# A change to a kernel

A Trainium2 kernel in raw Bass. Each change is traced through the code before it is run; then its result is given, and at the end why.

## The inputs

From the reference program:

~~~python
D_MODEL = 2048
BATCH = 1
SEQ = 256
DEPTH = 4
N_MIXERS = 3
ROPE_THETA = 10000.0
EPS = 1e-6
NEG = -1e30
DA_QK_DIM = 128
DA_V_DIM = 2 * DA_QK_DIM
DA_HEADS = D_MODEL // DA_V_DIM
DA_WIDTH = DA_HEADS * DA_V_DIM
DA_QBLOCK = 128
DA_IN = 2 * DA_HEADS * DA_QK_DIM * 2 + DA_WIDTH + DA_WIDTH
SW_HEAD_DIM = 64
SW_Q_HEADS = D_MODEL // SW_HEAD_DIM
SW_KV_HEADS = SW_Q_HEADS // 8
SW_GROUP = SW_Q_HEADS // SW_KV_HEADS
SW_WIDTH = SW_Q_HEADS * SW_HEAD_DIM
WINDOW = 128
SW_IN = SW_WIDTH + 2 * SW_KV_HEADS * SW_HEAD_DIM + SW_WIDTH
ML_HEADS = 8
ML_V_DIM = D_MODEL // ML_HEADS
ML_QK_DIM = ML_V_DIM // 2
ML_WIDTH = ML_HEADS * ML_V_DIM
ML_CHUNK = 64
ML_IN = 2 * ML_HEADS * ML_QK_DIM + ML_WIDTH + ML_WIDTH + 2 * ML_HEADS + ML_WIDTH
N_A = (DEPTH + 2) // 3
N_B = (DEPTH + 1) // 3
N_C = DEPTH // 3
kernel_name = "hybrid_diffattn_swa_sink_mlstm_gated"
_drawn_inputs = setup_inputs
def setup_inputs(seed: int = 0) -> dict:
    key = jax.random.key(seed)
    ks = jax.random.split(key, 16)
    f32 = jnp.float32
    nrm = lambda k, shape, s: jax.random.normal(k, shape, f32) * s
    x = jax.random.normal(ks[0], (BATCH, SEQ, D_MODEL), f32)
    positions = jnp.broadcast_to(jnp.arange(SEQ, dtype=jnp.int32), (BATCH, SEQ))
    norm_g = 1.0 + nrm(ks[1], (DEPTH, D_MODEL), 0.02)
    final_g = 1.0 + nrm(ks[2], (D_MODEL,), 0.02)
    da_w_in = nrm(ks[3], (N_A, D_MODEL, DA_IN), D_MODEL ** -0.5)
    da_w_out = nrm(ks[4], (N_A, DA_WIDTH, D_MODEL), DA_WIDTH ** -0.5)
    da_lambda = nrm(ks[5], (N_A, 4, DA_QK_DIM), 0.1)
    da_subln_g = 1.0 + nrm(ks[6], (N_A, DA_V_DIM), 0.02)
    sw_w_in = nrm(ks[7], (N_B, D_MODEL, SW_IN), D_MODEL ** -0.5)
    sw_w_out = nrm(ks[8], (N_B, SW_WIDTH, D_MODEL), SW_WIDTH ** -0.5)
    sw_sinks = nrm(ks[9], (N_B, SW_Q_HEADS), 0.5)
    ml_w_in = nrm(ks[10], (N_C, D_MODEL, ML_IN), D_MODEL ** -0.5)
    ib = nrm(ks[11], (N_C, ML_HEADS), 0.1)
    fb = 3.0 + nrm(ks[12], (N_C, ML_HEADS), 0.5)
    ml_b_gates = jnp.concatenate([ib, fb], axis=-1)
    ml_w_out = nrm(ks[13], (N_C, ML_WIDTH, D_MODEL), ML_WIDTH ** -0.5)
    ml_norm_g = 1.0 + nrm(ks[14], (N_C, ML_V_DIM), 0.02)
    return {"x": x, "positions": positions, "norm_g": norm_g, "final_g": final_g,
            "da_w_in": da_w_in, "da_w_out": da_w_out, "da_lambda": da_lambda, "da_subln_g": da_subln_g,
            "sw_w_in": sw_w_in, "sw_w_out": sw_w_out, "sw_sinks": sw_sinks,
            "ml_w_in": ml_w_in, "ml_b_gates": ml_b_gates, "ml_w_out": ml_w_out, "ml_norm_g": ml_norm_g}
def setup_inputs(seed=0):
    import zlib
    import numpy as np
    out = dict(_drawn_inputs(seed))
    spreads = {}
    factors = {'final_g': 2.766, 'da_subln_g': 4.482, 'sw_sinks': 5.723, 'ml_norm_g': 8.0}
    for name, (base, spread) in spreads.items():
        noise = np.random.default_rng([zlib.crc32(name.encode()), seed]).standard_normal(out[name].shape)
        drawn = base * np.exp(spread * noise) if base else spread * noise
        out[name] = __import__('jax').numpy.asarray(drawn.astype(out[name].dtype))
    for name, factor in factors.items():
        out[name] = (out[name] * factor).astype(out[name].dtype)
    return out
~~~

## The kernel

This version passes the check below. Parts that the changes do not touch are left out, as marked.

~~~python
import math
from contextlib import ExitStack
import numpy as np
import concourse.bass as bass
from concourse import mybir
P = 128
F32 = mybir.dt.float32
F32R = mybir.dt.float32r
I32 = mybir.dt.int32
ALU = mybir.AluOpType
ACT = mybir.ActivationFunctionType
AX_X = mybir.AxisListType.X
D = 2048
S = 256
T = S // P
KC = D // P
JW = 512
PAIRS = KC // 2
RING = 8
LAG = 4
# ... lines 21 to 25 left out
LAYERS = [("da", 0), ("sw", 0), ("ml", 0), ("da", 1)]
NL = len(LAYERS)
# ... lines 28 to 31 left out
BLK = 3 * P
# ... lines 33 to 35 left out
DA = dict(q_evac=11, q_T=10, q_copy=14, k_evac=19, k_T=18, k_copy=22, v_evac=27,
# ... lines 37 to 45 left out
COUNTS = {
    "tp_0":      ((0, 0, 4), (0, 4, 4), (0, 6, 4), (2, 3, 4)),
    "tp_1":      ((0, 0, 4), (0, 4, 4), (0, 6, 4), (3, 3, 4)),
    "sc_0":      ((0, 0, 0), (0, 3, 0), (0, 8, 0), (2, 2, 0)),
    "sc_1":      ((2, 0, 0), (0, 3, 0), (0, 5, 0), (2, 2, 0)),
    "t_hi":      ((0, 0, 16), (0, 4, 16), (0, 2, 16), (0, 4, 16)),
    "x_sq":      ((0, 0, 8), (0, 0, 8), (0, 0, 8), (0, 0, 8)),
    "roped":     ((0, 0, 0), (0, 4, 0), (2, 2, 0), (0, 0, 0)),
    "k_staged":  ((0, 0, 0), (0, 0, 0), (0, 1, 0), (0, 0, 0)),
    "v_staged":  ((0, 0, 0), (0, 0, 0), (0, 1, 0), (0, 0, 0)),
# ... lines 56 to 61 stand in the diff
    "g_scaled":  ((0, 0, 0), (0, 0, 0), (0, 2, 0), (0, 0, 0)),
    "ot_done":   ((0, 0, 0), (0, 0, 0), (0, 2, 0), (0, 0, 0)),
    "p_whole":   ((0, 0, 0), (0, 0, 0), (0, 0, 0), (0, 2, 0)),
    "p_lo":      ((0, 0, 0), (0, 0, 0), (0, 0, 0), (0, 2, 0)),
# ... lines 66 to 76 left out
def _bases():
    kinds = ["start"] + [k for k, _ in LAYERS]
    out = {}
    for name, by_kind in COUNTS.items():
        at, n = {}, 0
        for l, kind in enumerate(kinds):
# ... lines 83 to 92 left out
def in_iter(l, name, i, n):
    head, per, _ = _counts(l, name)
    return i * per + (BASE[name][l] + head + n)
# ... lines 96 to 100 left out
    for kind, _ in LAYERS:
# ... lines 102 to 111 left out
def emptied(l, j, i=0):
# ... lines 113 to 115 left out
    step = 2 * sum(w == who for w in EMPTIED_BY[LOOP0[l]:LOOP0[l] + per]) if in_loop else 0
    return who, i * step + 2 * sum(w == who for w in EMPTIED_BY[:j + 1])
class Own:
    def __init__(self, eng, sem):
        self.eng, self.sem, self.n, self.more = eng, sem, 0, 0
    def step(self, instruction):
        instruction.then_inc(self.sem, 1)
        self.n += 1
    def wait(self):
        self.eng.wait_ge(self.sem, self.more + self.n)
    def enter(self, i, per):
        self.at, self.per = self.n, per
        self.more = (i - 1) * per
    def leave(self):
        assert self.n - self.at == self.per, (self.n - self.at, self.per)
# ... lines 131 to 137 stand in the diff
    def __init__(self, l, phase, i, idx):
        self.l, self.kind, self.phase, self.i, self.idx = l, LAYERS[l][0], phase, i, idx
        self.period = PAIRS * ITER_JOBS[self.kind]
        self.first = isinstance(i, int)
        self.start = l == 0 and phase == "iter" and self.first
    def due(self, when):
        if self.phase == "iter" and when == self.idx:
            return self.i
        if self.phase == "iter" and when == self.idx + self.period and not self.first:
            return self.i - 1
        if self.phase == "out" and when == self.idx + self.period:
            return ITERS - 1
        return None
# ... lines 151 to 155 left out
def walk(eng, l, pair, own=None, who=None):
    kind = LAYERS[l][0]
# ... lines 158 to 174 left out
def build(nc, x, positions, norm_g, final_g, da_w_in, da_w_out, da_lambda, da_subln_g, sw_w_in, sw_w_out,
          sw_sinks, ml_w_in, ml_b_gates, ml_w_out, ml_norm_g, freqs, out):
    ctx = ExitStack()
    with ctx:
        def sb(name, shape, dt=F32):
            return ctx.enter_context(nc.sbuf_tensor(name, shape, dt))
        def sem(name):
            return ctx.enter_context(nc.semaphore(name))
# ... lines 183 to 187 left out
        qs, gs = (sb(n, [P, T, JW]) for n in ("qs", "gs"))
# ... lines 189 to 196 left out
        scr = sb("scr", [P, 8, BLK])
        scr_flat = scr[:].rearrange("p a b -> p (a b)")
# ... lines 199 to 204 left out
        mask_causal, mask_da, mask_sw = masks[:, P:2 * P], masks[:, 0:2 * P], masks[:, 2 * P:4 * P]
# ... lines 206 to 217 left out
        row_max, neg_max_t = sb("row_max", [P, 8, T]), sb("neg_max_t", [P, 8, T])
# ... lines 219 to 230 left out
        F_t = sb("F_t", [P, 3, 8])
        rcol = sb("rcol", [P, 3, 8])
        PAD = 64
        m_end = sb("m_end", [8, 1])
# ... lines 235 to 249 stand in the diff
                            for own, other in ((p_hi, v_hi), (p_lo, v_lo)))
        v_both = v_hi[:, 2 * BLK:2 * BLK + 2 * P].rearrange("p (t n) -> p t n", t=T)
        th_rows = th[:].rearrange("p t (c n) -> p (t c) n", c=2)
# ... lines 253 to 261 stand in the diff
        gate_rows = th[0:32, 0, 0:S]
        def bank(name):
            return ctx.enter_context(nc.psum_tensor(name, [P, 512], F32))
        acc = [[bank(f"acc{b}{t}") for t in range(T)] for b in range(2)]
        tp = [bank(f"tp{b}") for b in range(2)]
        sc = [bank(f"sc{b}") for b in range(2)]
        def ml_values(h, t):
            return (sc if t == 0 else tp)[h][:, 0:VW]
# ... lines 270 to 274 left out
        full = {n: sem(n + "_full") for n in ("tp_0", "tp_1", "sc_0", "sc_1")}
        free = {n: sem(n + "_free") for n in ("tp_0", "tp_1", "sc_0", "sc_1")}
        sig = {n: sem(n) for n in COUNTS if n not in full}
# ... lines 278 to 280 left out
        scores_seen = sem("scores_seen")
# ... lines 282 to 292 left out
        def scale_col(l, c2):
            kind, j = LAYERS[l]
            at = NL * KC + {"da": 2 * j, "ml": 4}.get(kind, 0) + c2
            return None if kind == "sw" else gcol[:, at:at + 1]
        @block.sync
        def _(sp):
            def load_x(n):
                cols = slice(JW * n, JW * n + JW)
                sp.dma_start(xres[:, :, cols], x[0, :, cols].rearrange("(t p) n -> p t n", p=P)).then_inc(x_in[n], 16)
# ... lines 302 to 314 left out
            def load_x0(c):
                cols = slice(S * c, S * c + S)
                sp.dma_start(xres[:, :, cols], x[0, :, cols].rearrange("(t p) n -> p t n", p=P)).then_inc(x0_in[c], 16)
# ... lines 318 to 385 left out
        def _(pool):
            own = Own(pool, pool_own)
            def select(ap, compare, fill, base, step, channel):
                pool.affine_select(out=ap, in_=ap, compare_op=compare, fill=fill, base=base,
                                   pattern=[[step, P]], channel_multiplier=channel).then_inc(consts, 1)
            own.step(pool.memset(ident[:], 0.0))
            own.wait()
# ... lines 393 to 401 left out
            own.wait()
# ... lines 403 to 407 left out
            def inverse_root(to, ms, ss, width):
                n = ms.shape[1]
                own.step(pool.tensor_tensor(ms, ss, inv_width[width][:, 0:n], ALU.mult))
                own.wait()
                own.step(pool.tensor_tensor(ms, ms, eps_t[:, 0:n], ALU.add))
                own.wait()
                return pool.tensor_tensor(to, ms, half_pow[:, 0:n], ALU.pow)
            for l in range(NL):
# ... lines 416 to 418 left out
                pool.tensor_scalar(rstd_half[:], rstd[:], 0.5, 0.0, ALU.mult, ALU.add).then_inc(rstd_ready, 1)
# ... lines 420 to 441 left out
        def _(act):
# ... lines 443 to 447 left out
            def start_up(idx):
# ... lines 449 to 459 left out
                if idx == 30:
                    act.wait_ge(wg_in, 16)
                    act.activation(wg_hi, wg_raw[:], ACT.Copy).then_inc(tables, 1)
# ... lines 463 to 485 left out
            def x_half_turned_hi(l, n, b):
                at = KC * (l + 1) + 4 * n + 2 * b
                cols = [gcol[:, at + c2:at + c2 + 1] for c2 in range(2)]
# ... lines 489 to 491 left out
            act.activation(junk_x[:, 0:1], ident[:, 0:1], ACT.Copy).then_inc(act_started, 1)
            act.wait_ge(free["sc_1"], 1)
# ... lines 494 to 497 left out
            def evac(l, J, i, b, dst, heads=None):
                act.wait_ge(pairs_done, PAIRS * (J + 1))
                act.wait_ge(rstd_ready, 2 * l + 2)
                for t in range(T):
# ... lines 502 to 504 left out
                    act.activation(dst[:, t], src, ACT.Copy, scale=rstd[:, t:t + 1]).then_inc(act_emptied, 1)
            def v_evac(l, J, i, b, dst, heads=None):
                act.wait_ge(pairs_done, PAIRS * (J + 1))
                act.wait_ge(rstd_ready, 2 * l + 2)
                for t in range(T):
# ... lines 510 to 512 left out
                    act.activation(dst[:, t], src, ACT.Copy, scale=rstd[:, t:t + 1]).then_inc(sig["v_hi"], 1)
# ... lines 514 to 518 left out
            def take(dst, name, b_ap, index):
                act.wait_ge(full[name], index + 1)
                act.activation(dst, b_ap, ACT.Copy).then_inc(free[name], 1)
            def exps(l, i, m, slot):
                scale = (128 if LAYERS[l][0] == "da" else 64) ** -0.5
                act.wait_ge(sig["neg_max"], in_iter(l, "neg_max", i, m + 1))
                for t in range(T):
                    cols = slice(0, P) if t == 0 else slice(P, BLK)
                    act.activation(scr[:, slot, cols], scr[:, slot, cols], ACT.Exp, bias=neg_max_t[:, slot, t:t + 1],
                                   scale=scale, accum_out=exp_sum[:, slot, t:t + 1]).then_inc(sig["exp_done"], 1)
            def squares(l, i, h, scale=None):
                ml = LAYERS[l][0] == "ml"
                act.wait_ge(full[f"sc_{h}"], in_iter(l, f"sc_{h}", i, 2 if ml else 3))
                if ml:
                    act.wait_ge(full[f"tp_{h}"], in_iter(l, f"tp_{h}", i, 2))
                for t in range(T):
# ... lines 535 to 537 left out
                    act.activation(junk_o[:], ml_values(h, t)[:, 0:S] if ml else sc[h][:, S * t:S * t + S], ACT.Square,
# ... lines 539 to 542 left out
                          index, [scale_col(l, 0), scale_col(l, 1)])
            def side_da(w, l):
                def job(i, j):
                    return LOOP0[l] + 4 * i + j
                par = LOOP0[l] % 2
# ... lines 548 to 558 stand in the diff
                    if (i := w.due(DA["softmax"] + m)) is not None:
                        exps(l, i, m, m)
                for h in range(2):
                    if (i := w.due(DA["p_copy"][h])) is not None:
                        act.wait_ge(full[f"tp_{h}"], in_iter(l, f"tp_{h}", i, 3))
                        act.activation(p_hi[:, h, :], tp[h][:, 0:BLK], ACT.Copy).then_inc(sig["p_hi"], 1)
                for h in range(2):
                    if (i := w.due(DA["ssq"][h])) is not None:
                        squares(l, i, h)
                if (i := w.due(DA["g_tanh"])) is not None:
                    tanh_half(l, job(i, 3), i, 1 - par, th)
                if (i := w.due(DA["o_split"])) is not None:
                    for b in range(2):
                        o_turned_hi(l, i, b, in_iter(l, f"tp_{b}", i, 3))
            def side_sw(w, l):
# ... lines 574 to 576 left out
                if (i := w.due(SW["v_stage"])) is not None:
                    wait_emptied(act, l, JOB0[l])
                    act.wait_ge(full["sc_1"], in_iter(l, "sc_1", i, 0))
                    act.activation(v_both[:, :, 0:64], ks[:, :, bass.ds(64 * i + S, 64)], ACT.Copy).then_inc(sig["v_hi"], 1)
                if (i := w.due(SW["q_evac"])) is not None:
# ... lines 582 to 588 stand in the diff
                        for a in range(2):
                            act.activation(q_part(True, b, a), q_turned(b, a), ACT.Copy).then_inc(sig["split_hi"], 1)
                for h in range(8):
                    if (i := w.due(SW["softmax"] + h)) is not None:
                        exps(l, i, h, h)
                    if (i := w.due(SW["p_copy"] + h)) is not None:
                        b, g = h % 2, h // 2
                        if b == 0:
                            act.wait_ge(full["sc_1"], in_iter(l, "sc_1", i, g))
                        act.wait_ge(full[f"tp_{b}"], in_iter(l, f"tp_{b}", i, 2 + g))
                        act.activation(sw_p_hi[g % 2][:, b, :], tp[b][:, 0:BLK], ACT.Copy).then_inc(sig["p_hi"], 1)
# ... lines 600 to 608 left out
            def side_sw_first(w, l):
                for g in range(4):
                    if (i := w.due(SW["o_sum"][g])) is not None:
                        act.wait_ge(full["sc_1"], in_iter(l, "sc_1", i, 2 + g))
                        if g or not isinstance(i, int) or i:
                            act.wait_ge(free["sc_1"], in_iter(l, "sc_1", i, 1 + g))
# ... lines 615 to 622 left out
            def side_ml(w, l):
# ... lines 624 to 626 left out
                if w.phase == "iter" and w.first:
# ... lines 628 to 639 left out
                    if w.idx == 17:
                        act.wait_ge(full["tp_1"], in_head(l, "tp_1", 3))
                        act.activation(exp_nm[:], tp[1][:, 0:16].rearrange("p (t h) -> p t h", t=T), ACT.Exp, scale=-1.0)\
                           .then_inc(free["tp_1"], 1)
# ... lines 644 to 651 left out
                for h in range(2):
                    if (i := w.due(ML["decay"][h])) is not None:
                        act.wait_ge(sig["decay_arg"], in_iter(l, "decay_arg", i, h + 1))
                        act.activation(scr[:, h, :], scr[:, h, :], ACT.Exp, scale=-1.0).then_inc(sig["exp_done"], 1)
                for h in range(2):
                    if (i := w.due(ML["weigh"][h])) is not None:
                        act.wait_ge(sig["p_whole"], in_iter(l, "p_whole", i, h + 1))
                        act.activation(p_hi[:, h, :], scr[:, 2 + h, :], ACT.Copy).then_inc(sig["p_hi"], 1)
# ... lines 660 to 676 left out
            def pair(w, j0, i, j, p):
# ... lines 678 to 693 left out
                act.activation(w_hi[:, q:q + 2, :], raw[:, q:q + 2, :], ACT.Copy).then_inc(hi_ready, 1)
# ... lines 695 to 701 left out
            for t in range(T):
                act.wait_ge(rstd_ready, 2 * NL + t + 1)
                for n in (1, 2):
                    part = xres[:, t, JW * n:JW * n + JW]
                    act.activation(part, part, ACT.Copy, scale=rstd[:, t:t + 1]).then_inc(y_act, 1)
# ... lines 707 to 709 left out
        def _(pe):
# ... lines 711 to 739 left out
            def three(out_ap, k_hi, k_lo, m_hi, m_lo, start, stop):
                pe.matmul(out_ap, k_hi, m_hi, start=start, stop=False)
                pe.matmul(out_ap, k_hi, m_lo, start=False, stop=False)
                return pe.matmul(out_ap, k_lo, m_hi, start=False, stop=stop)
# ... lines 744 to 748 left out
            def mixed(h, index):
# ... lines 750 to 752 left out
                _, last = weighted(sc[h][:, 0:S], sc[h][:, S:2 * S], h, va, vb)
                last.then_inc(full[name], 1)
            def side_da(w, l):
                if (i := w.due(DA["q_T"])) is not None:
                    pe.wait_ge(sig["roped"], in_iter(l, "roped", i, 2))
                    turn_eight(lambda t: qs[:, t, :], [in_iter(l, f"tp_{b}", i, 0) for b in range(2)])
                if (i := w.due(DA["k_T"])) is not None:
                    pe.wait_ge(sig["roped"], in_iter(l, "roped", i, 4))
                    turn_eight(lambda t: ks[:, t, :], [in_iter(l, f"tp_{b}", i, 1) for b in range(2)])
                for m in range(4):
                    if (i := w.due(DA["score"] + m)) is not None:
                        for b in range(2):
# ... lines 765 to 772 stand in the diff
                        fill_wait(f"tp_{h}", in_iter(l, f"tp_{h}", i, 2))
                        for c in range(3):
                            turn(tp[h][:, P * c:P * c + P], scr[:, 2 * h, P * c:P * c + P], f"tp_{h}" if c == 2 else None)
                    if (i := w.due(DA["pv"][h])) is not None:
                        pe.wait_ge(free[f"tp_{h}"], in_iter(l, f"tp_{h}", i, 3))
                        wait_emptied(pe, l, LOOP0[l] + 2, i)
                        mixed(h, in_iter(l, f"sc_{h}", i, 2))
                if (i := w.due(DA["o_T"])) is not None:
                    for b in range(2):
                        pe.wait_ge(free[f"sc_{b}"], in_iter(l, f"sc_{b}", i, 3))
                    turn_eight(lambda t: gs[:, t, :], [in_iter(l, f"tp_{b}", i, 3) for b in range(2)])
            def side_sw(w, l):
                if (i := w.due(SW["k_T"])) is not None:
                    pe.wait_ge(sig["k_staged"], in_iter(l, "k_staged", i, 1))
                    fill_wait("sc_1", in_iter(l, "sc_1", i, 0))
# ... lines 788 to 793 left out
                for g in range(4):
                    if (i := w.due(SW["pv"][g])) is not None:
# ... lines 796 to 798 left out
                        fill_wait("sc_1", in_iter(l, "sc_1", i, 1 + g))
                        oT = sc[1][:].rearrange("p (a n) -> p a n", a=2)
                        hi, lo = sw_p_hi[g % 2], sw_p_lo[g % 2]
                        pe.matmul(oT, v_both[:, 0, :], hi[:, :, 0:S], start=True, stop=False)
                        pe.matmul(oT, v_both[:, 0, :], lo[:, :, 0:S], start=False, stop=False)
                        pe.matmul(oT[:, :, P:S], v_both[:, 1, :], hi[:, :, S:BLK], start=False, stop=False)
                        pe.matmul(oT[:, :, P:S], v_both[:, 1, :], lo[:, :, S:BLK], start=False, stop=True)\
                          .then_inc(full["sc_1"], 1)
                for h in range(8):
                    if (i := w.due(SW["score"] + h)) is not None:
                        b = h // 4
                        if h == 0:
                            pe.wait_ge(free["sc_1"], in_iter(l, "sc_1", i, 1))
                        if h % 4 == 0:
                            pe.wait_ge(sig["split_lo"], in_iter(l, "split_lo", i, b + 1))
                        if h % 4 == 1:
# ... lines 815 to 824 stand in the diff
                        pe.wait_ge(sig["exp_done"], in_iter(l, "exp_done", i, 2 * h + 2))
                        fill_wait(f"tp_{b}", in_iter(l, f"tp_{b}", i, 1 + h // 2))
                        for c in range(3):
                            turn(tp[b][:, P * c:P * c + P], scr[:, h, P * c:P * c + P], f"tp_{b}" if c == 2 else None)
                for b in range(2):
                    if (i := w.due(SW["g_T"][b])) is not None:
                        pe.wait_ge(sig["g_scaled"], in_iter(l, "g_scaled", i, b + 1))
                        fill_wait(f"tp_{b}", in_iter(l, f"tp_{b}", i, 5))
                        for c in range(2):
                            for t in range(T):
                                turn(tp[b][:, S * c + P * t:S * c + P * t + P],
                                     gs[:, t, P * (2 * b + c):P * (2 * b + c) + P], f"tp_{b}" if c + t == 2 else None)
            def gates(w, l):
                if w.idx == 2:
# ... lines 839 to 843 left out
                    m.then_inc(full["tp_0"], 1)
                if w.idx == 4:
                    pe.wait_ge(free["tp_0"], in_head(l, "tp_0", 1))
                    for t in range(T):
                        m = pe.matmul(tp[1][:, 16 * t:16 * t + 16], gate_rows[:, P * t:P * t + P], fold[:], start=True, stop=True)
                    m.then_inc(full["tp_1"], 1)
                if w.idx == 7:
# ... lines 851 to 853 left out
                    pe.matmul(tp[1][:, 16:24], ones[:], lf[:, 0, :], start=True, stop=True).then_inc(full["tp_1"], 1)
# ... lines 855 to 916 left out
            def pair(w, j0, i, j, p):
# ... lines 918 to 920 left out
                slot = 2 * (p % LAG)
# ... lines 922 to 935 left out
                hi, lo = (ot_hi, ot_lo) if w.phase == "out" else (xt_hi, xt_lo)
                def chunk(k, t):
                    c = slice(P * t, P * t + P)
                    at = (slot + k - 2 * p) % RING
                    stop = k == KC - 1 or (j0 == J0_LAST and t == 1 and k == KC - RING - 1)
                    return three(acc[b][t][:], hi[:, k, c], lo[:, k, c], w_hi[:, at, :], w_lo[:, at, :], k == 0, stop)
                if J0_LAST == j0 and p >= PAIRS - LAG:
                    for k in (2 * p, 2 * p + 1):
                        m = chunk(k, 0)
                    if p == PAIRS - 1:
                        m.then_inc(tiles_done, 1)
                        wait_emptied(pe, NL - 1, J0_LAST - 1)
                        for n in range(2):
                            cols = slice(S * n, S * n + S)
                            for k in range(KC - RING, KC):
                                at = (slot + k - 2 * p) % RING
# ... lines 952 to 963 left out
                if w.start and w.idx == 5:
                    pe.wait_ge(gains_in, 48)
                    fill_wait("sc_1", 1)
                    pe.transpose(sc[1][:, 0:6], rows[64:70, :], ident[64:70, 64:70]).then_inc(full["sc_1"], 1)
# ... lines 968 to 976 left out
        def _(dve):
            own = Own(dve, dve_own)
            def chain(instruction):
                own.step(instruction)
                own.wait()
# ... lines 982 to 1007 left out
            dve.wait_ge(full["sc_1"], 1)
            dve.tensor_copy(gcol[:, 0:64], sc[1][:, 0:64]).then_inc(free["sc_1"], 1)
            dve.wait_ge(free["sc_1"], 1)
            def start_up(idx):
# ... lines 1012 to 1034 left out
                if idx == 15:
                    dve.wait_ge(full["sc_1"], 2)
                    dve.tensor_copy(gcol[:, 64:70], sc[1][:, 0:6]).then_inc(free["sc_1"], 1)
                    dve.wait_ge(free["sc_1"], 2)
                    for j, init in enumerate(inits):
                        cols = gcol[:, NL * KC + 2 * j:NL * KC + 2 * j + 2]
# ... lines 1041 to 1065 left out
            def x_half_turned_lo(l, n, b):
                at = KC * (l + 1) + 4 * n + 2 * b
# ... lines 1068 to 1074 left out
            def sum_squares(l):
                dve.wait_ge(sig["x_sq"], in_out(l, "x_sq", 8))
                dve.tensor_reduce(x_sum[:], x_ss[:], AX_X, ALU.add).then_inc(x_summed, 1)
            x_half_turned_lo(-1, 0, 0)
            def take(dst, name, b_ap, index):
                dve.wait_ge(full[name], index + 1)
                dve.tensor_copy(dst, b_ap).then_inc(free[name], 1)
            def rope(buf, t, heads, half, cos, sin, width, before):
# ... lines 1083 to 1088 left out
                own.step(dve.tensor_tensor(a, xv, c, ALU.mult))
                for side in range(2):
                    s = sin[:, t, side, :].unsqueeze(1).to_broadcast([P, heads, half])
                    own.step(dve.tensor_tensor(b[:, :, side, :], xv[:, :, 1 - side, :], s, ALU.mult))
                own.wait()
                dve.tensor_tensor(buf[:, t, 0:width], rope_a[:, 0:width], rope_b[:, 0:width], ALU.add)\
                   .then_inc(sig["roped"], 1)
            def row_maxima(l, i, m, slot, bank, index, mask):
                kind = LAYERS[l][0]
                name = f"sc_{bank}"
# ... lines 1099 to 1108 stand in the diff
                    op = dve.tensor_scalar(neg_max_t[:, slot, :], row_max[:, slot, :], -(128 ** -0.5), None, ALU.mult)
                else:
                    op = dve.tensor_scalar(neg_max_t[:, slot, :], row_max[:, slot, :], -(64 ** -0.5),
                                           sink_cur[:, slot:slot + 1], ALU.mult, ALU.min)
                op.then_inc(sig["neg_max"], 1)
            def gate(l, J, i, b, base_ap=None):
                dve.wait_ge(pairs_done, PAIRS * (J + 1))
                for t in range(T):
                    if base_ap is None:
                        dve.wait_ge(sig["tanh_done"], in_iter(l, "tanh_done", i, t + 1))
                        own.step(dve.tensor_scalar(th[:, t, :], th[:, t, :], 1.0, 0.5, ALU.add, ALU.mult))
                    else:
                        own.step(dve.tensor_scalar(base_ap[:, t, :], base_ap[:, t, :], 1.0, 0.25, ALU.add, ALU.mult))
                        own.wait()
                        dve.wait_ge(sig["tanh_done"], in_iter(l, "tanh_done", i, t + 1))
                        own.step(dve.scalar_tensor_tensor(th[:, t, :], th[:, t, :], 1.0, base_ap[:, t, :], ALU.add, ALU.mult))
                own.wait()
# ... lines 1126 to 1141 left out
            def v_rest(l, i, b, hi, lo, heads=None):
                for t in range(T):
# ... lines 1144 to 1147 left out
                    dve.scalar_tensor_tensor(lo[:, t], src, rstd[:, t:t + 1], hi[:, t].bitcast(F32), ALU.mult, ALU.subtract)\
                       .then_inc(dve_emptied, 1)
            def side_da(w, l):
                n_da = LAYERS[l][1]
                par = LOOP0[l] % 2
                for t in range(T):
                    if (i := w.due(DA["q_evac"] + t)) is not None:
                        wait_emptied(dve, l, LOOP0[l], i)
                        rope(qs, t, 4, 64, cos_a, sin_a, JW, in_iter(l, "roped", i, t))
# ... lines 1157 to 1166 stand in the diff
                for h in range(2):
                    if (i := w.due(DA["diff"][h])) is not None:
                        dve.wait_ge(sig["exp_done"], in_iter(l, "exp_done", i, 4 * h + 4))
                        chain(dve.reciprocal(exp_inv[:, 2 * h:2 * h + 2, :], exp_sum[:, 2 * h:2 * h + 2, :]))
                        chain(dve.tensor_scalar(exp_inv[:, 2 * h + 1, :], exp_inv[:, 2 * h + 1, :], lam[:, n_da:n_da + 1],
                                                None, ALU.mult))
                        blocks = (slice(0, P), slice(P, BLK))
                        for t, c in enumerate(blocks):
                            e1 = scr[:, 2 * h + 1, c]
                            own.step(dve.tensor_scalar(e1, e1, exp_inv[:, 2 * h + 1, t:t + 1], None, ALU.mult))
                        own.wait()
# ... lines 1178 to 1197 left out
            def side_sw(w, l):
                par = LOOP0[l] % 2
                for g in range(4):
                    if (i := w.due(SW["o_sum"][g])) is not None:
                        if g == 0:
                            wait_emptied(dve, l, LOOP0[l] + 1, i)
                        dve.wait_ge(full["sc_1"], in_iter(l, "sc_1", i, 2 + g))
                        dve.wait_ge(sig["o_rest"], in_iter(l, "o_rest", i, g + 1))
                        for a in range(2):
# ... lines 1207 to 1210 left out
                            else:
                                op.then_inc(free["sc_1"], 1)
# ... lines 1213 to 1219 left out
                if (i := w.due(SW["k_stage"])) is not None:
                    dve.wait_ge(sig["roped"], in_head(l, "roped", 2))
                    for a in range(2):
                        own.step(dve.tensor_copy(k_stage[:, :, a, :], ks[:, :, bass.ds(64 * i, 64)]))
                    dve.tensor_copy(sink_cur[:], sinks[:, bass.ds(8 * i, 8)]).then_inc(sig["k_staged"], 1)
                if (i := w.due(SW["v_stage"] + 1)) is not None:
                    dve.wait_ge(sig["v_hi"], in_iter(l, "v_hi", i, 1))
                    dve.tensor_tensor(v_both[:, :, 64:P], ks[:, :, bass.ds(64 * i + S, 64)], v_both[:, :, 0:64].bitcast(F32),
                                      ALU.subtract).then_inc(sig["v_staged"], 1)
# ... lines 1229 to 1235 stand in the diff
                        for a in range(2):
                            dve.wait_ge(sig["split_hi"], in_iter(l, "split_hi", i, 2 + 2 * b + a))
                            op = dve.tensor_tensor(q_part(False, b, a), q_turned(b, a), q_part(True, b, a).bitcast(F32),
                                                   ALU.subtract)
# ... lines 1240 to 1243 left out
                for g in range(2):
                    four = slice(4 * g, 4 * g + 4)
# ... lines 1246 to 1253 left out
                for g in range(2):
                    if (i := w.due(SW["g_scale"][g])) is not None:
                        four = slice(4 * g, 4 * g + 4)
                        wait_emptied(dve, l, LOOP0[l] + 1, i)
                        own.wait()
# ... lines 1259 to 1264 left out
                for b in range(2):
                    rows_b = th_rows[:, 2 * b:2 * b + 2, :]
                    if (i := w.due(SW["o_gate"][b])) is not None:
                        dve.wait_ge(full[f"tp_{b}"], in_iter(l, f"tp_{b}", i, 6))
                        dve.wait_ge(free["sc_1"], in_iter(l, "sc_1", i, 3 + 2 * b))
                        own.wait()
                        dve.tensor_tensor(th[:, b, :], tp[b][:], th[:, b, :], ALU.mult).then_inc(free[f"tp_{b}"], 1)
# ... lines 1272 to 1276 left out
                for h in range(8):
# ... lines 1278 to 1281 left out
                    if (i := w.due(SW["p_copy"] + 1 + h)) is not None:
# ... lines 1283 to 1285 left out
                        dve.tensor_tensor(sw_p_lo[g % 2][:, b, :], tp[b][:, 0:BLK], sw_p_hi[g % 2][:, b, :].bitcast(F32),
                                          ALU.subtract).then_inc(free[f"tp_{b}"], 1)
# ... lines 1288 to 1300 left out
            def gates(w, l):
# ... lines 1302 to 1304 left out
                if w.idx == 7:
                    dve.wait_ge(full["tp_0"], in_head(l, "tp_0", 1))
                    chain(dve.tensor_tensor(fold[:], ident[0:32, 0:16], ident[0:32, 16:32], ALU.add))
                    dve.tensor_copy(gate_rows, tp[0][0:32, 0:S]).then_inc(free["tp_0"], 1)
                if w.idx == 9:
                    dve.wait_ge(full["tp_1"], in_head(l, "tp_1", 1))
                    dve.wait_ge(rstd_ready, 2 * l + 2)
                    own.step(dve.scalar_tensor_tensor(gz[:, 0, :], tp[1][:, 0:16], rstd[:, 0:1], gbias[:], ALU.mult, ALU.add))
                    dve.scalar_tensor_tensor(gz[:, 1, :], tp[1][:, 16:32], rstd[:, 1:2], gbias[:], ALU.mult, ALU.add)\
                       .then_inc(free["tp_1"], 1)
                    own.wait()
                    dve.wait_ge(free["tp_1"], in_head(l, "tp_1", 1))
                    z = gz[:, :, 8:16]
                    dve.scalar_tensor_tensor(lf_a[:], z, -1.0, z, ALU.mult, ALU.min).then_inc(gate_dve, 1)
                if w.idx == 10:
                    dve.wait_ge(gate_act, 1)
                    dve.tensor_scalar(lf_u[:], lf_e[:], 1.0, None, ALU.add).then_inc(gate_dve, 1)
# ... lines 1322 to 1327 left out
                    dve.scalar_tensor_tensor(lf[:], gz[:, :, 8:16], 0.0, lf[:], ALU.min, ALU.add).then_inc(gate_dve, 1)
                if w.idx == 12:
                    dve.wait_ge(full["tp_1"], in_head(l, "tp_1", 2))
                    dve.tensor_copy(F_t[:].rearrange("p a b -> p (a b)"), tp[1][:, 0:24]).then_inc(free["tp_1"], 1)
                    dve.wait_ge(free["tp_1"], in_head(l, "tp_1", 2))
                    own.step(dve.tensor_tensor(rcol[:, 2, :], gz[:, 1, 0:8], F_t[:, 1, :], ALU.subtract))
                    chain(dve.tensor_tensor(rcol[:, 0, :], gz[:, 0, 0:8], F_t[:, 0, :], ALU.subtract))
                    dve.tensor_tensor(rcol[:, 1, :], rcol[:, 0, :], F_t[:, 2, :], ALU.add).then_inc(gate_dve, 1)
                if w.idx == 14:
                    dve.wait_ge(full["tp_0"], in_head(l, "tp_0", 2))
                    r = tp[0][0:8, :].rearrange("p (a t n) -> p a t n", a=2, t=T)
                    own.step(dve.tensor_copy(run_a[:, :, PAD:PAD + P], r[:, 0]))
                    dve.tensor_copy(F_r[:], r[:, 1]).then_inc(free["tp_0"], 1)
                    dve.wait_ge(free["tp_0"], in_head(l, "tp_0", 2))
                    own.wait()
                for n in range(7):
                    if w.idx == 14 + n // 4:
                        step = 2 ** n
# ... lines 1346 to 1348 left out
                if w.idx == 20:
                    dve.wait_ge(free["sc_1"], in_head(l, "sc_1", 2))
                    own.step(dve.memset(ml_v_hi[:, :, :, S:VW].bitcast(F32), 1.0))
                    dve.memset(ml_v_lo[:, :, :, S:VW].bitcast(F32), 0.0).then_inc(gate_dve, 1)
                if w.idx == 15:
# ... lines 1354 to 1358 left out
                    hi, lo = (m_split[at:at + 8].rearrange("p (t n) -> p t n", t=T) for at in (0, 32))
                    dve.tensor_tensor(m_r[:], top, F_r[:], ALU.add).then_inc(gate_dve, 1)
                    chain(dve.tensor_copy(hi, top))
                    dve.tensor_tensor(lo, top, hi.bitcast(F32), ALU.subtract).then_inc(gate_dve, 1)
            to_view = scr_flat[:, 4 * BLK:4 * BLK + T * JW].rearrange("p (t n) -> p t n", t=T)
            def side_ml(w, l):
# ... lines 1365 to 1369 left out
                for h in range(2):
# ... lines 1371 to 1388 left out
                    if (i := w.due(ML["weigh"][h])) is not None:
# ... lines 1390 to 1393 left out
                        own.wait()
                        dve.sem_inc(free[f"sc_{h}"])
                        dve.sem_inc(sig["p_whole"])
# ... lines 1397 to 1401 left out
                if (i := w.due(ML["den"])) is not None:
# ... lines 1403 to 1407 left out
                    own.wait()
# ... lines 1409 to 1419 left out
                if (i := w.due(ML["mix"])) is not None:
                    own.wait()
# ... lines 1422 to 1432 left out
            def add_residual(l, n):
                b = (OUT0[l] + n) % 2
                dve.wait_ge(pairs_done, PAIRS * OUT0[l] + X_END[n])
                for t in range(T):
                    part = xres[:, t, JW * n:JW * n + JW]
                    dve.tensor_tensor(part, part, acc[b][t][:], ALU.add).then_inc(dve_emptied, 1)
            def pair(w, j0, i, j, p):
# ... lines 1440 to 1451 left out
                dve.tensor_tensor(w_lo[:, q:q + 2, :], raw[:, q:q + 2, :], w_hi[:, q:q + 2, :].bitcast(F32),
                                  ALU.subtract).then_inc(lo_ready, 1)
# ... lines 1454 to 1463 left out
            def add_and_square(t, n):
                cols = slice(JW * last + S * n, JW * last + S * n + S)
# ... lines 1466 to 1472 left out
            for t in range(T):
# ... lines 1474 to 1476 left out
                own.wait()
# ... lines 1478 to 1507 left out
~~~

## The check

Each version is built for the chip and then run in the instruction-level simulator with its race detector on. The run must end, and the outputs must be finite and agree with the reference within bounds. A version can fail by a data race, a semaphore race, a deadlock, NaN or inf, wrong values, a read of memory that it has not written, or a refusal by the build. The simulator fills memory that was never written with NaN and refuses most reads of bytes that still belong to an earlier tile.

## Change 1, to the kernel above

~~~diff
--- before.py
+++ after.py
@@ -56,6 +56,7 @@
     "split_hi":  ((0, 0, 0), (0, 0, 0), (0, 5, 0), (0, 0, 0)),
     "split_lo":  ((0, 0, 0), (0, 0, 0), (0, 2, 0), (0, 0, 0)),
     "neg_max":   ((0, 0, 0), (0, 4, 0), (0, 8, 0), (0, 0, 0)),
+    "qk_hi":     ((0, 0, 0), (0, 4, 0), (0, 0, 0), (0, 0, 0)),
     "v_hi":      ((0, 0, 0), (0, 2, 0), (0, 1, 0), (0, 2, 0)),
     "p_hi":      ((0, 0, 0), (0, 2, 0), (0, 8, 0), (0, 2, 0)),
     "o_rest":    ((0, 0, 0), (0, 0, 0), (0, 4, 0), (0, 0, 0)),
@@ -131,7 +132,7 @@
         self.n += (ITERS - 2) * self.per
         self.more = 0
 OWN_STEPS = {
-    ("dve", "da"): 26, ("dve", "sw"): 26, ("dve", "ml"): 13,
+    ("dve", "da"): 26, ("dve", "sw"): 34, ("dve", "ml"): 13,
     ("pool", "da"): 4, ("pool", "sw"): 0, ("pool", "ml"): 2,
 }
 class Place:
@@ -235,15 +236,17 @@
         exp_nm = sb("exp_nm", [P, T, 8])
         VW = S + 2
         with ExitStack() as place:
-            qT, kT = (place.enter_context(nc.sbuf_tensor(n, [P, 4, S], F32)) for n in ("qT", "kT"))
-            v_all = place.enter_context(nc.sbuf_tensor("v_all", [P, T * 2 * VW], F32))
+            q0, k0 = (place.enter_context(nc.sbuf_tensor(n, [P, 4, P], F32)) for n in ("q0", "k0"))
+            q1_hi, q1_lo = (place.enter_context(nc.sbuf_tensor(n, [P, 4, P], F32R)) for n in ("q1_hi", "q1_lo"))
+            kT_hi, kT_lo = (place.enter_context(nc.sbuf_tensor(n, [P, 4, S], F32R)) for n in ("kT_hi", "kT_lo"))
         with ExitStack() as place:
             q_split = place.enter_context(nc.sbuf_tensor("q_split", [P, 8, S], F32R))
-            k_hi, k_lo = (place.enter_context(nc.sbuf_tensor(n, [P, S], F32R)) for n in ("k_hi", "k_lo"))
+            k_pair = place.enter_context(nc.sbuf_tensor("k_pair", [P, T, 2, P], F32R))
             o_rest = place.enter_context(nc.sbuf_tensor("o_rest", [64, 2, S], F32))
         picks, m_split = sb("picks", [P, 8, P], F32R), sb("m_split", [P, S], F32R)
         fold = sb("fold", [32, 16])
-        vs = v_all[:, 0:T * JW].rearrange("p (t n) -> p t n", t=T)
+        k_hi, k_lo = (k_pair[:, :, n, :] for n in range(2))
+        qT, kT = (a[:].rearrange("p (h t) n -> p h (t n)", t=T) for a in (q0, k0))
         da_v_hi, da_v_lo = (a[:, 0:T * JW].rearrange("p (t n) -> p t n", t=T) for a in (v_hi, v_lo))
         ml_v_hi, ml_v_lo = (a[:].rearrange("p (t h n) -> p t h n", t=T, h=2) for a in (v_hi, v_lo))
         sw_p_hi, sw_p_lo = ([own, other[:, 0:2 * BLK].rearrange("p (h n) -> p h n", h=2)]
@@ -253,9 +256,11 @@
         def q_part(hi, b, a):
             at = 64 * (a if hi else 1 - a)
             return q_split[at:at + 64].rearrange("p (b c a) n -> p b a c n", b=2, a=2)[:, b, a]
+        def turned(b):
+            return tp[b][:].rearrange("p (c n) -> p c n", c=2)
         def q_turned(b, a):
             return tp[b][64 * a:64 * a + 64, :].rearrange("p (c n) -> p c n", c=2)
-        vs_row, gs_row = (a[0:8].rearrange("p t n -> p (t n)") for a in (vs, gs))
+        vs_row, gs_row = scr_flat[0:8], gs[0:8].rearrange("p t n -> p (t n)")
         RUN = T * (PAD + P)
         run_a, run_b = (vs_row[:, RUN * n:RUN * n + RUN].rearrange("p (t n) -> p t n", t=T) for n in range(2))
         F_r, m_r = (gs_row[:, S * n:S * n + S].rearrange("p (t n) -> p t n", t=T) for n in range(2))
@@ -548,11 +553,15 @@
                 if (i := w.due(DA["q_evac"])) is not None:
                     evac(l, job(i, 0), i, par, qs)
                 if (i := w.due(DA["q_copy"])) is not None:
-                    take(qT[:, 0:2, :], "tp_0", tp[0][:], in_iter(l, "tp_0", i, 0))
+                    for b in range(2):
+                        act.wait_ge(full[f"tp_{b}"], in_iter(l, f"tp_{b}", i, 1))
+                        act.activation(q1_hi[:, 2 * b:2 * b + 2, :], turned(b)[:, :, P:S], ACT.Copy).then_inc(sig["qk_hi"], 1)
                 if (i := w.due(DA["k_evac"])) is not None:
                     evac(l, job(i, 1), i, 1 - par, ks)
                 if (i := w.due(DA["k_copy"])) is not None:
-                    take(kT[:, 0:2, :], "tp_0", tp[0][:], in_iter(l, "tp_0", i, 1))
+                    for b in range(2):
+                        act.wait_ge(full[f"tp_{b}"], in_iter(l, f"tp_{b}", i, 2))
+                        act.activation(kT_hi[:, 2 * b:2 * b + 2, :], turned(b), ACT.Copy).then_inc(sig["qk_hi"], 1)
                 if (i := w.due(DA["v_evac"])) is not None:
                     v_evac(l, job(i, 2), i, par, da_v_hi)
                 for m in range(4):
@@ -582,7 +591,8 @@
                     evac(l, LOOP0[l] + 2 * i, i, par, qs)
                 if (i := w.due(SW["k_copy"])) is not None:
                     act.wait_ge(full["sc_1"], in_iter(l, "sc_1", i, 1))
-                    act.activation(k_hi[:], sc[1][:, 0:S], ACT.Copy).then_inc(sig["split_hi"], 1)
+                    act.activation(k_hi, sc[1][:, 0:S].rearrange("p (t n) -> p t n", t=T), ACT.Copy)\
+                       .then_inc(sig["split_hi"], 1)
                 for b in range(2):
                     if (i := w.due(SW["q_hi"][b])) is not None:
                         act.wait_ge(full[f"tp_{b}"], in_iter(l, f"tp_{b}", i, 1))
@@ -765,8 +775,9 @@
                             pe.wait_ge(free[f"tp_{b}"], in_iter(l, f"tp_{b}", i, 2))
                         name, s = f"sc_{m % 2}", sc[m % 2]
                         fill_wait(name, in_iter(l, name, i, m // 2))
-                        pe.matmul(s[:, 0:P], qT[:, m, 0:P], kT[:, m, 0:P], start=True, stop=True)
-                        pe.matmul(s[:, P:BLK], qT[:, m, P:S], kT[:, m, :], start=True, stop=True).then_inc(full[name], 1)
+                        pe.matmul(s[:, 0:P], q0[:, m, :], k0[:, m, :], start=True, stop=True)
+                        three(s[:, P:BLK], q1_hi[:, m, :], q1_lo[:, m, :], kT_hi[:, m, :], kT_lo[:, m, :], True, True)\
+                            .then_inc(full[name], 1)
                 for h in range(2):
                     if (i := w.due(DA["p_T"][h])) is not None:
                         pe.wait_ge(sig["diff_done"], in_iter(l, "diff_done", i, 2 * h + 2))
@@ -815,10 +826,9 @@
                             pe.wait_ge(free[f"tp_{b}"], in_iter(l, f"tp_{b}", i, 1))
                         fill_wait("sc_0", in_iter(l, "sc_0", i, h))
                         q = q_split[:, h, :]
-                        pe.matmul(sc[0][:, 0:P], q[:, 0:P], k_hi[:, 0:P], start=True, stop=False)
-                        pe.matmul(sc[0][:, 0:P], q[:, 0:P], k_lo[:, 0:P], start=False, stop=True)
-                        pe.matmul(sc[0][:, P:BLK], q[:, P:S], k_hi[:], start=True, stop=False)
-                        pe.matmul(sc[0][:, P:BLK], q[:, P:S], k_lo[:], start=False, stop=True).then_inc(full["sc_0"], 1)
+                        pe.matmul(sc[0][:, 0:S], q[:, 0:P], k_pair[:, 0].rearrange("p a n -> p (a n)"), start=True, stop=True)
+                        pe.matmul(sc[0][:, S:2 * S], q[:, P:S], k_hi, start=True, stop=False)
+                        pe.matmul(sc[0][:, S:2 * S], q[:, P:S], k_lo, start=False, stop=True).then_inc(full["sc_0"], 1)
                 for h in range(8):
                     if (i := w.due(SW["p_T"] + h)) is not None:
                         b = h % 2
@@ -1099,10 +1109,19 @@
                 dve.wait_ge(full[name], index + 1)
                 dve.sem_inc(scores_seen)
                 s = sc[bank]
-                own.step(dve.tensor_tensor_reduce(scr[:, slot, 0:P], s[:, 0:P], mask_causal, 1.0, -3e38, ALU.add,
-                                                  ALU.max, row_max[:, slot, 0:1]))
-                dve.tensor_tensor_reduce(scr[:, slot, P:BLK], s[:, P:BLK], mask, 1.0, -3e38, ALU.add,
-                                         ALU.max, row_max[:, slot, 1:2]).then_inc(free[name], 1)
+                if kind == "sw":
+                    own.step(dve.tensor_tensor(scr[:, slot, 0:P], s[:, P:S], mask_causal, ALU.add))
+                    own.step(dve.tensor_tensor_reduce(scr[:, slot, P:BLK], s[:, S:2 * S], mask, 1.0, -3e38, ALU.add,
+                                                      ALU.max, row_max[:, slot, 1:2]))
+                    own.wait()
+                    dve.sem_inc(scores_seen)
+                    dve.tensor_tensor_reduce(scr[:, slot, 0:P], s[:, 0:P], scr[:, slot, 0:P], 1.0, -3e38, ALU.add,
+                                             ALU.max, row_max[:, slot, 0:1]).then_inc(free[name], 1)
+                else:
+                    own.step(dve.tensor_tensor_reduce(scr[:, slot, 0:P], s[:, 0:P], mask_causal, 1.0, -3e38, ALU.add,
+                                                      ALU.max, row_max[:, slot, 0:1]))
+                    dve.tensor_tensor_reduce(scr[:, slot, P:BLK], s[:, P:BLK], mask, 1.0, -3e38, ALU.add,
+                                             ALU.max, row_max[:, slot, 1:2]).then_inc(free[name], 1)
                 own.wait()
                 dve.wait_ge(free[name], index + 1)
                 if kind == "da":
@@ -1157,10 +1176,16 @@
                     if (i := w.due(DA["k_evac"] + t)) is not None:
                         wait_emptied(dve, l, LOOP0[l] + 1, i)
                         rope(ks, t, 4, 64, cos_a, sin_a, JW, in_iter(l, "roped", i, 2 + t))
-                if (i := w.due(DA["q_copy"])) is not None:
-                    take(qT[:, 2:4, :], "tp_1", tp[1][:], in_iter(l, "tp_1", i, 0))
-                if (i := w.due(DA["k_copy"])) is not None:
-                    take(kT[:, 2:4, :], "tp_1", tp[1][:], in_iter(l, "tp_1", i, 1))
+                for n, (at, whole, hi, lo, cols) in enumerate((("q_copy", q0, q1_hi, q1_lo, slice(P, S)),
+                                                               ("k_copy", k0, kT_hi, kT_lo, slice(0, S)))):
+                    if (i := w.due(DA[at])) is not None:
+                        for b in range(2):
+                            two = slice(2 * b, 2 * b + 2)
+                            dve.wait_ge(full[f"tp_{b}"], in_iter(l, f"tp_{b}", i, n + 1))
+                            dve.wait_ge(sig["qk_hi"], in_iter(l, "qk_hi", i, 2 * n + b + 1))
+                            dve.tensor_copy(whole[:, two, :], turned(b)[:, :, 0:P])
+                            dve.tensor_tensor(lo[:, two, :], turned(b)[:, :, cols], hi[:, two, :].bitcast(F32), ALU.subtract)\
+                               .then_inc(free[f"tp_{b}"], 1)
                 for m in range(4):
                     if (i := w.due(DA["softmax"] + m)) is not None:
                         row_maxima(l, i, m, m, m % 2, in_iter(l, f"sc_{m % 2}", i, m // 2), mask_da)
@@ -1229,7 +1254,8 @@
                 if (i := w.due(SW["k_copy"])) is not None:
                     dve.wait_ge(full["sc_1"], in_iter(l, "sc_1", i, 1))
                     dve.wait_ge(sig["split_hi"], in_iter(l, "split_hi", i, 1))
-                    dve.tensor_tensor(k_lo[:], sc[1][:, 0:S], k_hi[:].bitcast(F32), ALU.subtract).then_inc(free["sc_1"], 1)
+                    dve.tensor_tensor(k_lo, sc[1][:, 0:S].rearrange("p (t n) -> p t n", t=T), k_hi.bitcast(F32), ALU.subtract)\
+                       .then_inc(free["sc_1"], 1)
                 for b in range(2):
                     if (i := w.due(SW["q_lo"][b])) is not None:
                         dve.wait_ge(full[f"tp_{b}"], in_iter(l, f"tp_{b}", i, 1))
~~~

### Trace

1. The hunks, in order.
- COUNTS: new semaphore `qk_hi`, 4 per iteration in the da column.
- OWN_STEPS: dve/sw goes from 26 to 34.
- Allocation: the first `place` scope now holds `q0`, `k0`, `q1_hi`, `q1_lo`, `kT_hi`, `kT_lo`. `v_all` goes. `k_hi`/`k_lo` become views of `k_pair`, and `qT`/`kT` become views of `q0`/`k0`.
- `turned(b)` is a view of `tp[b]`. `vs_row` moves from `v_all` to `scr_flat[0:8]`.
- ACT da: copies from both `tp` banks into `q1_hi` and `kT_hi`, incrementing `qk_hi`. Its `take` calls go.
- ACT sw: the `k_hi` copy gets a [P,2,128] shape.
- PE da: one fp32 matmul plus `three`, in `sc[m % 2]`.
- PE sw: three matmuls over all of `sc[0]`.
- DVE `row_maxima`: an sw branch with an extra step and a second `scores_seen` increment.
- DVE da: a copy and a subtraction per bank, incrementing `free[tp_b]`.
- DVE sw: the `k_lo` subtraction is reshaped.

2. Own-step count. `row_maxima` runs 8 times per sw iteration (`sc_0` count 8). The new branch has two `own.step` calls where the old code had one, so 26 + 8 = 34 and the assert in `leave` holds. The da copy adds no step, so 26 stands.

3. `qk_hi` and `tp` counts. ACT increments `qk_hi` twice at `q_copy` and twice at `k_copy`, which is 4. DVE waits for `2 * n + b + 1` = 1, 2, 3, 4, in ACT's order tp_0, tp_1, tp_0, tp_1. In layer 0, trip 0 waits for 1..4 and trip 1 for 5..8. The old `take` waited for `index + 1`, that is 1 and 2, which matches the new waits on `full`. `free[tp_b]` still gets one increment per fill, now from DVE on both banks.

4. Can ACT and DVE read one `tp` bank together? The Trainium skill, "PSUM — Partial Sum Buffer", counts a ScalarE read against a VectorE read on one bank as a collision. DVE reads `tp[b]` only after `qk_hi` signals the completed ACT copy of that bank. ACT's copy of `tp[1]` overlaps only DVE's work on `tp[0]`. These are different banks, so no collision arises.

5. Are `q0` and `k0` ordered before PE reads them? `dve.tensor_copy(whole[:, two, :], ...)` carries no increment. PE waits `free[tp_b] >= in_iter(.., 2)`, which the following subtraction raises. The passing sw code pairs `own.step` copies with a later signalling instruction. The same PSUM page states that the VectorE queue is strict FIFO and that an update attached to an engine instruction fires on completion. The copy enters the datapath ahead of the subtraction, whose 256 or 512 elements follow it. This is a residual risk, not a demonstrated fault.

6. Overwrite across trips. ACT's `q1_hi` write in trip i+1 waits on `full[tp_b]`, raised by PE transposes that follow trip i's score matmuls. Matmuls complete in program order, so those reads are finished. DVE's writes of `q0`, `k0` and the lo parts sit behind the same wait.

7. Da score values. `turned(b)[:, c, :]` holds head 2b+c with 256 tokens, the layout the old `qT[:, 0:2, :]` received. `q0[:, m]` and `k0[:, m]` are tokens 0..127, giving `s[:, 0:128]`. `three` multiplies `q1` (tokens 128..255) by 256 keys into `s[:, 128:384]`. Its `start=True` clears the bank's bits but not the first result, and that group is already closed. The dropped lo·lo term is the approximation `chunk` already makes.

8. Sw score values. `k_pair[:, 0]` flattens to [hi keys 0..127 | lo keys 0..127], so `sc[0][:, 0:128]` is q·k_hi and `[:, 128:256]` is q·k_lo. `k_hi` has shape [P,2,128] with step 256 and gives keys 0..255 into columns 256..511, and `k_lo` accumulates there. Columns 0..511 are exactly one 2 KiB bank. DVE forms `s[:, P:S] + mask_causal`, then adds `s[:, 0:P]`, which equals the old accumulated sum plus the mask. `s[:, S:2*S]` plus the 256-wide `mask` fills `scr[:, slot, P:BLK]`. Each instruction has one PSUM input. `own.wait()` orders the `scr` write before it is read again, and `free` rides on the last reader of the bank.

9. Does the second `dve.sem_inc(scores_seen)` break a wait? `scores_seen` is not in COUNTS, and the printed lines show only its creation and increments. Any wait on it would be in the left-out lines. Both increments follow a wait and precede a `tensor_tensor_reduce`. On the printed lines nothing waits on this semaphore. It gains 8 more per sw iteration.

10. Views used by ml. `q0` is [P,4,128], so `qT` is [P,2,256], which fits the 2 heads per ml iteration. The ml writes and reads of `qT`/`kT` are left out. They keep the same names, F32 dtype and width S, and only heads 0 and 1 exist now.

11. `vs_row` in `scr`. RUN = 2·(64+128) = 384 = BLK, so `run_a` is `scr[0:8, 0, :]` and `run_b` is `scr[0:8, 1, :]`, inside the 3072 elements. The pad columns are read by the scan, and their memset is among the left-out lines. If it ran only at start-up, the old `v_all` bytes would have been overwritten where that scope is aliased. The old `v_all` began at 8192 B and `q_split` covers 0..8191, so `k_hi`, `k_lo` and `o_rest` lay over it in layer 1. The pads therefore have to be set after layer 1, under the same names.

12. Who else touches `scr` slots 0 and 1 then? The sw layer's PE transposes read `scr[:, h]`, and the last sw iteration's tail runs in the "out" phase of layer 1. The gates code at idx 14 waits `full["tp_0"]`, raised by a later PE instruction, so those reads are complete. ACT's `exps` finish before PE's transposes through `exp_done`. The ml `decay` writes to slots 0 and 1 are made by DVE in the same queue, and their timing constants are left out. `top` is read at idx 15 by DVE only, with `chain` in between. `to_view` starts at slot 4, clear of both runs.

13. Space and aliasing. First scope before: 4096 + 4096 + 4·1032 = 12320 B. After: 2·2048 + 2·2048 + 2·4096 = 16384 B. The second scope is 8192 + 2048 + 2048 = 12288 B. Growth is 4064 B per partition, and the total cannot be formed from the printed lines. The F32R hi/lo operands are written by ACT copy and DVE subtraction, the form `w_hi` and `w_lo` use, and matmul operands are paired F32 with F32 and F32R with F32R.

14. Weighing. The counts, waits, banks and layouts agree on every printed line, and no fault is certain. The possible faults, in order, are a race report on the unsignalled `q0`/`k0` copy, a race on `run_a`/`run_b` in `scr`, and a refusal for space. The riskiest new access is PE's read of `q0`/`k0`. It is closed by `pe.wait_ge(free[f"tp_{b}"], in_iter(l, f"tp_{b}", i, 2))`, met by the subtraction issued after the copy on the FIFO vector queue. The forecast is a pass.

Verdict before the run: it passes the check (chance of passing: 62 in 100).

### Result

The version passed the check. It also gave the right result on a Trainium2 chip.

## Why change 1 passed

A near version failed with a data race:

~~~text
PsumBankConflict: PSUM bank conflict (core 0): Activation READ(tp0) and the earlier DVE READ(tp0) both use PSUM bank 4, partitions 0-31, and nothing orders them: the earlier instruction is DVE instruction #63 and engine Activation is only synchronized with DVE instructions through #62.
Prior Instruction I-10678 : DVE TensorCopy wait:S[tp_0_full]>=5 out=[dt.float32@q0_set:[[512, 128], [1, 256]]] in=[dt.float32@tp0_set:[[512, 128], [256, 2], [1, 128]]] 
Current Instruction I-1830 : ACT Activation wait:S[tp_0_full]>=5 out=[dt.float32r@q1_hi_set:[[512, 128], [1, 256]]] in=[dt.float32@tp0_set+128:[[512, 128], [256, 2], [1, 128]], 0, 1, 0] func=ActivationFunctionType.Copy  update:S[qk_hi]++1
~~~

From that version to this one:

~~~diff
--- before.py
+++ after.py
@@ -1183,6 +1183,6 @@
                             two = slice(2 * b, 2 * b + 2)
                             dve.wait_ge(full[f"tp_{b}"], in_iter(l, f"tp_{b}", i, n + 1))
+                            dve.wait_ge(sig["qk_hi"], in_iter(l, "qk_hi", i, 2 * n + b + 1))
                             dve.tensor_copy(whole[:, two, :], turned(b)[:, :, 0:P])
-                            dve.wait_ge(sig["qk_hi"], in_iter(l, "qk_hi", i, 2 * n + b + 1))
                             dve.tensor_tensor(lo[:, two, :], turned(b)[:, :, cols], hi[:, two, :].bitcast(F32), ALU.subtract)\
                                .then_inc(free[f"tp_{b}"], 1)
~~~

At the da `q_copy` and `k_copy` the change makes ScalarE and VectorE both read each `tp` bank; before it, the da `take` calls gave ACT `tp[0]` and DVE `tp[1]`. The deciding rule comes from the Trainium skill, "PSUM — Partial Sum Buffer": two engines on one bank and quadrant at once collide, reads against reads included, even at disjoint columns. The message agrees.

The line that keeps it right is `dve.wait_ge(sig["qk_hi"], in_iter(l, "qk_hi", i, 2 * n + b + 1))`, standing before `dve.tensor_copy(whole[:, two, :], turned(b)[:, :, 0:P])`. ACT's copy raises `qk_hi` on completion, so both DVE reads of that bank follow it.

The near version put this wait after the copy. The subtraction needs `hi` as data, so it was still guarded, but the copy waited only on `full`. The message shows this: I-10678, the DVE copy from `tp0` into `q0`, and I-1830, the ACT copy from `tp0` at offset 128 into `q1_hi`, both wait `tp_0_full>=5` and nothing orders them. That fits `q_copy` in the first trip of layer 0: 4 start fills plus 1. The columns are disjoint, the bank is the same. The near version on a chip: not run.

The trace in hindsight. Step 4 decided it: DVE reads `tp[b]` only after `qk_hi`. Step 14 ranked PE's read of `q0`/`k0` as riskiest; the near version broke at the bank instead.

Step 12 names only DVE in "The ml `decay` writes to slots 0 and 1 are made by DVE": ACT also writes them, in place, with `act.activation(scr[:, h, :], scr[:, h, :], ACT.Exp, scale=-1.0)`, behind `sig["decay_arg"]`.

Steps 6 (`DA["score"]` timing), 9, 10, 11 and 12 rested on left-out lines; step 11 also guessed the allocator's placement.

The result settles three doubts: the build had space for 4064 B more, and the detector reported no race on the unsignalled `q0`/`k0` copy or on `run_a`/`run_b` in `scr`.

To carry over. When a change makes ScalarE and VectorE both read one PSUM bank, check that the wait on the other engine's completion stands before the first read of that bank, not only before the instruction that uses its data. Disjoint columns of the same bank and quadrant do not separate the reads.
